# A change to a kernel

A Trainium2 kernel in raw Bass. Each change is traced through the code before it is run; then its result is given, and at the end why.

## The inputs

From the reference program:

~~~python
D_MODEL = 1024
BATCH = 1
SEQ = 1024
DEPTH = 2
DEC_BATCH = 1
DEC_SEQ = 64
PAST_LEN = 512
CHUNK = 64
QBLOCK = 128
N_BRANCH = 3
BRANCH_W = D_MODEL // 2
H_RET = 4
DV_RET = BRANCH_W // H_RET
DK_RET = DV_RET // 2
ROPE_BASE = 10000.0
H_FOX = 8
HD_FOX = BRANCH_W // H_FOX
H_GDN = 4
DK_GDN = BRANCH_W // H_GDN
DV_GDN = BRANCH_W // H_GDN
CONV_W = 4
CONV_CH = 2 * H_GDN * DK_GDN + H_GDN * DV_GDN
NORM_EPS = 1e-6
IN_SPLITS = (H_RET * DK_RET, H_RET * DK_RET, H_RET * DV_RET, BRANCH_W,
             H_FOX * HD_FOX, H_FOX * HD_FOX, H_FOX * HD_FOX, H_FOX, BRANCH_W,
             H_GDN * DK_GDN, H_GDN * DK_GDN, H_GDN * DV_GDN, H_GDN, H_GDN, BRANCH_W,
             N_BRANCH * D_MODEL)
IN_W = sum(IN_SPLITS)
kernel_name = 'hybrid_stream_encoder_step'
_drawn_inputs = setup_inputs
def setup_inputs(seed: int = 0) -> dict:
    key = jax.random.key(seed)
    ks = jax.random.split(key, 24)
    f32 = jnp.float32
    def nrm(k, shape, s):
        return jax.random.normal(k, shape, f32) * s
    dt = jnp.exp(jax.random.uniform(ks[15], (DEPTH, H_GDN), f32, np.log(1e-3), np.log(1e-1)))
    return {
        'x_prompt': nrm(ks[0], (BATCH, SEQ, D_MODEL), 1.0),
        'x_sample': nrm(ks[1], (DEC_BATCH, DEC_SEQ, D_MODEL), 1.0),
        'c_prompt': nrm(ks[2], (BATCH, D_MODEL), 1.0),
        'c_sample': nrm(ks[3], (DEC_BATCH, D_MODEL), 1.0),
        'cache_fox_k': nrm(ks[4], (DEPTH, DEC_BATCH, H_FOX, PAST_LEN, HD_FOX), 1.0),
        'cache_fox_v': nrm(ks[5], (DEPTH, DEC_BATCH, H_FOX, PAST_LEN, HD_FOX), 1.0),
        'cache_fox_logf': jax.nn.log_sigmoid(3.0 + nrm(ks[6], (DEPTH, DEC_BATCH, H_FOX, PAST_LEN), 1.0)),
        'state_ret': nrm(ks[7], (DEPTH, DEC_BATCH, H_RET, DK_RET, DV_RET), 1.0),
        'state_gdn': nrm(ks[8], (DEPTH, DEC_BATCH, H_GDN, DK_GDN, DV_GDN), 0.1),
        'state_gdn_conv': nrm(ks[9], (DEPTH, DEC_BATCH, CONV_W - 1, CONV_CH), 1.0),
        'norm_w': 1.0 + nrm(ks[10], (DEPTH, D_MODEL), 0.1),
        'ada_w': nrm(ks[11], (DEPTH, D_MODEL, 3 * D_MODEL), 0.5 * D_MODEL ** -0.5),
        'ada_b': nrm(ks[12], (DEPTH, 3 * D_MODEL), 0.02),
        'w_in': nrm(ks[13], (DEPTH, D_MODEL, IN_W), D_MODEL ** -0.5),
        'fox_f_bias': jax.random.uniform(ks[14], (DEPTH, H_FOX), f32, 1.0, 5.0),
        'gdn_a_log': jnp.log(jax.random.uniform(ks[16], (DEPTH, H_GDN), f32, 1.0, 16.0)),
        'gdn_dt_bias': dt + jnp.log(-jnp.expm1(-dt)),
        'gdn_conv_w': nrm(ks[17], (DEPTH, CONV_W, CONV_CH), CONV_W ** -0.5),
        'ret_norm_w': 1.0 + nrm(ks[18], (DEPTH, BRANCH_W), 0.1),
        'gdn_norm_w': 1.0 + nrm(ks[19], (DEPTH, DV_GDN), 0.1),
        'w_branch': nrm(ks[20], (DEPTH, N_BRANCH, BRANCH_W, D_MODEL), BRANCH_W ** -0.5),
        'w_out': nrm(ks[21], (DEPTH, D_MODEL, D_MODEL), D_MODEL ** -0.5),
        'final_norm_w': 1.0 + nrm(ks[22], (D_MODEL,), 0.1),
    }
def setup_inputs(seed=0):
    import zlib
    import numpy as np
    out = dict(_drawn_inputs(seed))
    spreads = {}
    factors = {'cache_fox_k': 5.094,
     'cache_fox_v': 3.835,
     'cache_fox_logf': 8.0,
     'ret_norm_w': 3.648,
     'gdn_norm_w': 3.593}
    for name, (base, spread) in spreads.items():
        noise = np.random.default_rng([zlib.crc32(name.encode()), seed]).standard_normal(out[name].shape)
        drawn = base * np.exp(spread * noise) if base else spread * noise
        out[name] = jnp.asarray(drawn.astype(out[name].dtype))
    for name, factor in factors.items():
        out[name] = (out[name] * factor).astype(out[name].dtype)
    return out
~~~

## The kernel

This version passes the check below. Parts that the changes do not touch are left out, as marked.

~~~python
from contextlib import ExitStack
import numpy as np
import concourse.bass as bass
from concourse import mybir
F32 = mybir.dt.float32
F32R = mybir.dt.float32r
ALU = mybir.AluOpType
ACT = mybir.ActivationFunctionType
AXX = mybir.AxisListType.X
P = 128
D = 1024
DEPTH = 2
SEQ = 1024
DEC = 64
PAST = 512
TOK = SEQ + DEC
NTILE = SEQ // P + 1
PADTOK = NTILE * P
SEGS = [(0, 364), (364, 364), (728, TOK - 728)]
STREAMS = [(0, 512), (512, 512), (SEQ, DEC)]
KC = D // P
EPS = 1e-6
N_BLOCKS = 77
FKEYS = SEQ + PAST + DEC
# ... lines 25 to 27 left out
PIECES = [(3, 0, SEQ), (UW - DEC, SEQ, DEC)]
RAW_SEGS = [[(3, 0, 364)], [(367, 0, 364)], [(731, 0, SEQ - 728), (UW - DEC, SEQ - 728, DEC)]]
LEVELS = [2, 4, 8, 16, 32, 64]
GAMMA = [1.0 - 2.0 ** (-5.0 - h) for h in range(4)]
# ... lines 32 to 38 stand in the diff
        same = (i[:, None] // (2 * s)) == (i[None, :] // (2 * s))
        lev.append((same & ((i[:, None] // s) % 2 == 0) & ((i[None, :] // s) % 2 == 1)).astype(float))
    causal = np.where(i[None, :] > i[:, None], 1e30, 0.0)
# ... lines 42 to 48 stand in the diff
    ang = (inv.astype(np.float32)[:, None] * pos[None, :]).astype(np.float32)
    cos = np.cos(ang.astype(np.float64))
    sin = np.sin(ang.astype(np.float64))
    rot = np.stack([np.tile(cos, (4, 1)), np.concatenate([-sin, sin, -sin, sin])], axis=1)
    ret = []
    for g in range(2):
        gam = GAMMA[2 * g:2 * g + 2]
        dist = np.abs(i[:, None] - i[None, :])
        seen = (i[:, None] // 64) <= (i[None, :] // 64)
        dt = np.concatenate([np.where(seen, 0.125 * x ** dist, 0.0) for x in gam], axis=1)
        per = np.repeat(gam, 64)
        dq = per[:, None] ** (i[None, :] + 1)
        kd = 0.125 * per[None, :] ** (P - 1 - i)[:, None]
        kds = 0.125 * per[None, :] ** np.maximum(DEC - 1 - i, 0)[:, None]
        dc = np.stack([per ** P, per ** DEC], axis=1)
        ret.append(np.concatenate([dt, dq, kd, kds, dc], axis=1))
    f = np.float32
    return masks.astype(f), rot.astype(f), np.stack(ret).astype(f)
RETC = 2 * P + P + 2 * P + 2
def build(nc, A, O):
    with ExitStack() as ctx:
        def sb(name, shape, dt=F32):
            return ctx.enter_context(nc.sbuf_tensor("sb_" + name, shape, dt))
        sems = []
        def sem(name):
            s = ctx.enter_context(nc.semaphore(name))
            sems.append(s)
            return s
# ... lines 77 to 79 left out
        raw_qk = sb("raw_qk", [P, 2, UW])
        masks = sb("masks", [P, 13, P])
        cT = sb("cT", [P, KC, 2])
        consts = sb("consts", [P, 4])
# ... lines 84 to 90 stand in the diff
        def scratch(name, shape):
            return nc.dram_tensor("scratch_" + name, shape, F32, kind="Internal").ap()
        dx = scratch("x", (KC, P, TOK))
        do = scratch("o", (12, P, TOK))
        dfk = scratch("fcum", (8, FKEYS))
        dg = scratch("g", (4, PADTOK))
        db = scratch("beta", (4, PADTOK))
        slot_loaded = [sem(f"slot_loaded_{i}") for i in range(6)]
# ... lines 99 to 101 left out
        params_loaded = sem("params_loaded")
# ... lines 103 to 108 left out
        proj_done = sem("proj_done")
        evacuated = sem("evacuated")
        bank_ready = sem("bank_ready")
        act_took = sem("act_took")
        dve_took = sem("dve_took")
        stored = sem("stored")
        act_step = sem("act_step")
        dve_step = sem("dve_step")
        squares = sem("squares")
        squares_used = sem("squares_used")
        roots = sem("roots")
# ... lines 120 to 124 left out
        tap_done = sem("tap_done")
        conv_done = sem("conv_done")
        silu_done = sem("silu_done")
        normed = sem("normed")
        decays = sem("decays")
        exps = sem("exps")
        level_mask = sem("level_mask")
        level_x = sem("level_x")
        state_ready = sem("state_ready")
        chain_pe = sem("chain_pe")
        rhs_ready = sem("rhs_ready")
        upd_ready = sem("upd_ready")
        out_pe = sem("out_pe")
# ... lines 138 to 143 stand in the diff
        scaled = sem("scaled")
        gate_pe = sem("gate_pe")
        cleared = sem("cleared")
        nums = [s.num for s in sems]
        clear = range(min(nums), max(nums) + 1)
        assert len(clear) == len(sems)
        def barrier():
            nc.multi_engine_barrier(list(nc.engines), sems_to_clear=clear)
        def ln_chain(eng, ins, count, s):
            count[0] += 1
            ins.then_inc(s, 1)
            eng.wait_ge(s, count[0])
        class Ring:
            def __init__(self, owners, first, banks):
                self.owners, self.first, self.banks = owners, first, banks
            def bank(self, n):
                return self.first + n % self.banks
            def acquire(self, pe, n):
                m = n - self.banks
                if m >= 0 and not isinstance(self.owners[m], str):
                    pe.wait_ge(*self.owners[m])
                elif m >= 0:
                    who = self.owners[m]
                    pe.wait_ge(act_took if who == "act" else dve_took,
                               sum(o == who for o in self.owners[:m + 1]))
# ... lines 169 to 172 left out
        def project(pe, e, first_bank, banks, slot, done=None, src=None, after=None):
            for s, (a, w) in enumerate(SEGS):
                if e + s >= banks:
                    pe.wait_ge(evacuated, e + s - banks + 1)
                for k in range(KC):
                    if after is not None and s == 0:
                        pe.wait_ge(after, k + 1)
                    mm = three(pe, ps[:, first_bank + (e + s) % banks, 0:w], ws[:, slot, 0, k, :],
# ... lines 181 to 190 left out
        def turns(gen, n):
            for _ in range(n):
                next(gen, None)
        def take(act, e, first_bank, banks, dst, func=ACT.Copy):
# ... lines 195 to 197 left out
        def take_into(act, e, s, first_bank, banks, buf):
            act.wait_ge(proj_done, e + 1)
            for u, c, w in RAW_SEGS[s]:
                ins = act.activation(buf[:, u:u + w], ps[:, first_bank + e % banks, c:c + w], ACT.Copy)
            ins.then_inc(evacuated, 1)
        def take_raw(act, e, e0, first_bank, banks):
            x, s = divmod(e - e0, 3)
            take_into(act, e, s, first_bank, banks, raw_qk[:, x, :])
        def split_block(pool, slot, to, n):
            pool.tensor_copy(ws[:, to, 0], wraw[:, slot]).then_inc(split_hi, 1)
            pool.wait_ge(split_hi, n)
            pool.tensor_tensor(ws[:, to, 1], wraw[:, slot], ws[:, to, 0].bitcast(F32), ALU.subtract)\
                .then_inc(split_ready, 1)
        def split_blocks(pool, last_entry):
            nb = len(last_entry)
            for b in range(2, nb + 2):
                pool.wait_ge(proj_done, last_entry[b - 2])
                if b >= nb:
                    pool.wait_ge(slot_loaded[b - nb], 16)
                split_block(pool, b % nb, b % 2, b - 1)
# ... lines 218 to 225 left out
        def sum_features(pe, ring, n, sq):
            for s, (a, w) in enumerate(SEGS):
                ring.acquire(pe, n + s)
                pe.matmul(ps[:, ring.bank(n + s), 0:w], ones, sq[:, a:a + w],
                          start=True, stop=True).then_inc(bank_ready, 1)
# ... lines 231 to 234 left out
        def Q4(ap):
            return ap.rearrange("p (t c) -> p t c", c=P)
        def tiles_of(mask):
            return mask.unsqueeze(1).to_broadcast([P, NTILE, P])
        G3 = [(0, 4), (4, 4), (8, 1)]
# ... lines 240 to 399 left out
                    def link(ins):
                        ln_chain(dve, ins, st, dve_step)
# ... lines 402 to 464 left out
        def root_pair(act, ring, n, r):
            for s, (a, w) in enumerate(SEGS):
                act.wait_ge(bank_ready, n + s + 1)
                act.activation(r[:, a:a + w], ps[:, ring.bank(n + s), 0:w], ACT.Sqrt, bias=eps_c,
                               scale=1.0 / P).then_inc(act_took, 1)
        def finish_head(dve, link, need, raw, r, w_col, z):
            dve.wait_ge(act_took, need)
            link(dve.reciprocal(r, r))
            link(dve.scalar_tensor_tensor(raw, raw, w_col, r, ALU.mult, ALU.mult))
            dve.tensor_tensor(z, z, raw, ALU.mult).then_inc(out_done, 1)
        def retention_group(L, g, ph):
            work = ph.enter_context(nc.sbuf_tensor("sb_ret", [P, 13 * PADTOK + 11 * P + RETC + 8 + 4096], F32))
            def slab(i):
                return work[:, i * PADTOK:(i + 1) * PADTOK]
# ... lines 479 to 611 left out
                    def taken(m):
                        if m < 6:
                            a, w = SEGS[m % 3]
                            take(act, 5 + m, B0, NB, zs[m // 3][:, a:a + w], ACT.Silu)
                        else:
                            take_raw(act, 5 + m, 11, B0, NB)
# ... lines 618 to 629 left out
                    def square(h):
                        act.wait_ge(act_took, 3 * (h + 1))
                        act.activation(sq, raw[h], ACT.Square).then_inc(squares, 1)
# ... lines 633 to 658 left out
                    def link(ins):
                        ln_chain(dve, ins, st, dve_step)
# ... lines 661 to 714 left out
        def fox_group(L, g, ph):
# ... lines 716 to 720 left out
            V = work[:, at:at + 13 * P].rearrange("p (t c) -> p t c", c=P)
# ... lines 722 to 728 left out
            PT = work[:, at:at + 2048].rearrange("p (b c) -> p b c", b=2)
# ... lines 730 to 757 left out
            with nc.Block() as block:
# ... lines 759 to 860 left out
                    def taken(m):
                        if m < 3:
                            a, w = SEGS[m]
                            take(act, 3 + m, B0, NB, zs[:, a:a + w], ACT.Silu)
                        else:
                            take_raw(act, 3 + m, 6, B0, NB)
# ... lines 867 to 877 left out
                def _(dve):
                    st = [0]
                    def link(ins):
                        ln_chain(dve, ins, st, dve_step)
                    def maxima(s):
# ... lines 883 to 890 left out
                        src = ps[0:rows, 2 * (s % 2):2 * (s % 2) + 2, :].rearrange("p b c -> p (b c)")
# ... lines 892 to 917 left out
                    for s, (t, h) in enumerate(steps):
# ... lines 919 to 924 left out
                        for c in range(0, len(blk), 4):
                            part = blk[c:c + 4]
                            n = entry[("p", s, c // 4)]
                            full = sum(1 for b in part if b[1] == P)
                            dve.wait_ge(bank_ready, n + 1)
                            src = ps[:, 4 + n % 2, 0:P * len(part)].rearrange("p (b c) -> p b c", c=P)
                            dst = PT[:, s % 2, P * c:P * (c + len(part))].rearrange("p (b c) -> p b c", c=P)
                            if full:
                                ins = dve.tensor_copy(dst[:, 0:full, 0:rows], src[:, 0:full, 0:rows])
                            else:
                                ins = dve.tensor_copy(dst[0:DEC, 0, 0:rows], src[0:DEC, 0, 0:rows])
                            ins.then_inc(dve_took, 1)
# ... lines 937 to 939 left out
                        link(dve.reciprocal(mx[0:rows, s, 4:5], mx[0:rows, s, 3:4]))
                        n = entry[("v", s)]
                        dve.wait_ge(bank_ready, n + 1)
                        dve.tensor_scalar(otok[0:rows, t % 2, 64 * h:64 * h + 64], ps[0:rows, 4 + n % 2, 0:64],
                                          mx[0:rows, s, 4:5], None, ALU.mult).then_inc(dve_took, 1)
                    keep(8)
                    dve.wait_ge(dve_took, entry[("o", 8)] + 1)
                    dve.wait_ge(evacuated, 6)
# ... lines 948 to 994 stand in the diff
                    for x in range(3):
                        sp.dma_start(ub[x][:, 3 + SEQ:6 + SEQ], row("hist", gi * 3 + x)).then_inc(hist_loaded, 16)
                    sp.dma_start(cw, row("cwT", gi)).then_inc(params_loaded, 16)
                    sp.dma_start(nw, row("gnwT", L)).then_inc(params_loaded, 16)
                    sp.dma_start(Grow, dg[bass.ds(g, 1), :].rearrange("a c -> (a c)").partition_broadcast(P))\
                        .then_inc(params_loaded, 16)
                    sp.dma_start(brow, db[bass.ds(g, 1), :].rearrange("a c -> (a c)").partition_broadcast(P))\
                        .then_inc(params_loaded, 16)
                    with nc.allow_non_contiguous_dma(reason="a small turn of gates"):
                        sp.dma_start(gcol, dg[bass.ds(g, 1), :].rearrange("a (t p) -> (a p) t", p=P))\
                            .then_inc(params_loaded, 16)
                        sp.dma_start(bcol, db[bass.ds(g, 1), :].rearrange("a (t p) -> (a p) t", p=P))\
                            .then_inc(params_loaded, 16)
                    sp.dma_start(S[:, 2, :], row("sgdn", gi)).then_inc(params_loaded, 16)
                    for x in range(3):
                        if x == 2:
                            sp.wait_ge(evacuated, 3)
                        sp.dma_start(row("p_conv", gi * 3 + x), ub[x][:, SEQ:SEQ + 3]).then_inc(stored, 16)
                        sp.dma_start(row("s_conv", gi * 3 + x), ub[x][:, UW - 3:UW]).then_inc(stored, 16)
                    reload_weights(sp, L * N_BLOCKS + 31 + g * 4 + 4, 4)
# ... lines 1015 to 1027 stand in the diff
                        pass
                    fill = blocks(pe, [(3, 1), (6, 2), (9, 3)], B0, NB)
                    def turn(first, src):
                        for n, (t, c) in enumerate(G3):
                            ring.acquire(pe, first + n)
                            for j in range(c):
# ... lines 1034 to 1091 stand in the diff
                        pe.matmul(ps[:, 2, 0:P], Q4(Kd)[:, t, :], Ui, start=True, stop=True)\
# ... lines 1093 to 1103 stand in the diff
                        for u, a, w in ((0, 0, SEQ), (3 + SEQ, SEQ, DEC)):
# ... lines 1105 to 1175 stand in the diff
                    def link(ins):
                        ln_chain(dve, ins, st, dve_step)
                    dve.memset(ub[2][:, 0:3], 0.0).then_inc(cleared, 1)
                    dve.memset(S[:, 1, :], 0.0).then_inc(cleared, 1)
                    dve.memset(qT[:, TOK:PADTOK], 0.0).then_inc(cleared, 1)
                    dve.memset(kT[:, TOK:PADTOK], 0.0).then_inc(cleared, 1)
                    dve.memset(vT[:, TOK:PADTOK], 0.0).then_inc(cleared, 1)
# ... lines 1183 to 1191 stand in the diff
                                                               cw[:, 4 * x + j:4 * x + j + 1], c[:, b:b + w],
# ... lines 1193 to 1265 stand in the diff
                                                 ALU.mult, ALU.add).then_inc(rhs_ready, 1)
                        dve.wait_ge(chain_pe, 3 * i + 2)
                        if i >= 4:
                            dve.wait_ge(out_pe, i - 3)
                        dve.tensor_copy(Ui, ps[:, 1, 0:P]).then_inc(upd_ready, 1)
                        src = S[:, 2 if t == 8 else t % 2, :]
                        dst = S[:, 2 if t == 8 else (t + 1) % 2, :]
                        dve.wait_ge(chain_pe, 3 * i + 3)
                        if t == 8:
# ... lines 1275 to 1284 stand in the diff
            work = ph.enter_context(nc.sbuf_tensor("sb_merged", [P, KC * TOK + TOK], F32))
            mg = work[:, 0:KC * TOK].rearrange("p (k t) -> p k t", k=KC)
            os = ph.enter_context(nc.sbuf_tensor("sb_o_split", [P, 2, 4, TOK], F32R))
            wbs = ph.enter_context(nc.sbuf_tensor("sb_wb_split", [P, 2, 2, 4, P], F32R))
            extra = work[:, KC * TOK:KC * TOK + TOK]
            def gate(u, s):
                if u < 2:
                    return [(raw_qk[:, u, b:b + w], c, w) for b, c, w in RAW_SEGS[s]]
                a, w = SEGS[s]
# ... lines 1294 to 1299 left out
            first = L * N_BLOCKS + 47
            with nc.Block() as block:
                @block.sync
                def _(sp):
                    def load_o(n):
                        for k in range(4):
                            sp.dma_start(os[:, 1, k, :].bitcast(F32), do[4 * n + k]).then_inc(o_loaded, 16)
                    def load_wb(u):
                        sp.dma_start(wb_raw(u), row("wbr", L * NU + u)).then_inc(branch_loaded[u % 4], 16)
                    def load_block(b):
                        sp.dma_start(wraw[:, b % 4], row("wblk", first + b)).then_inc(slot_loaded[b % 4], 16)
# ... lines 1311 to 1501 left out
    for first in (fox, gdn):
# ... lines 1503 to 1528 left out
    masks, rot, retc = shape_constants()
# ... lines 1530 to 1564 left out
    def conv(v):
        return v.reshape(DEPTH, 4, 3, P, 3).transpose(0, 4, 2, 1, 3).reshape(DEPTH, 1, 3, 1536)
# ... lines 1567 to 1573 left out
    return tuple(np.ascontiguousarray(v) for v in out)
~~~

## The check

Each version is built for the chip and then run in the instruction-level simulator with its race detector on. The run must end, and the outputs must be finite and agree with the reference within bounds. A version can fail by a data race, a semaphore race, a deadlock, NaN or inf, wrong values, a read of memory that it has not written, or a refusal by the build. The simulator fills memory that was never written with NaN and refuses most reads of bytes that still belong to an earlier tile.

## Change 1, to the kernel above

~~~diff
--- before.py
+++ after.py
@@ -32,7 +32,7 @@
 def shape_constants():
     i = np.arange(P)
     ident = np.eye(P)
-    incl = (i[:, None] <= i[None, :]).astype(float)
+    future = np.where(i[:, None] > i[None, :], 1e30, 0.0)
     strict = (i[:, None] < i[None, :]).astype(float)
     lev = []
     for s in [1] + LEVELS:
@@ -42,7 +42,7 @@
     swap = np.zeros((P, P))
     for r in range(P):
         swap[(r // 64) * 64 + (r + 32) % 64, r] = 1.0
-    masks = np.stack([ident, np.ones((P, P)), incl, strict, causal, swap] + lev, axis=1)
+    masks = np.stack([ident, np.ones((P, P)), future, strict, causal, swap] + lev, axis=1)
     half = 32
     inv = np.float32(10000.0) ** (-np.arange(half, dtype=np.float32) / np.float32(half))
     pos = np.concatenate([np.arange(SEQ), PAST + np.arange(DEC)]).astype(np.float32)
@@ -84,7 +84,7 @@
         nwT = sb("nwT", [P, KC])
         adab = sb("adab", [P, 24])
         modT = sb("modT", [P, 24, 2])
-        ident, ones, incl, strict = (masks[:, m, :] for m in range(4))
+        ident, ones, future, strict = (masks[:, m, :] for m in range(4))
         causal, swap = masks[:, 4, :], masks[:, 5, :]
         eps_c, l2_c, one_c = consts[:, 0:1], consts[:, 1:2], consts[:, 2:3]
         ps = ctx.enter_context(nc.psum_tensor("ps", [P, 8, 512], F32))
@@ -138,6 +138,8 @@
         out_took = sem("out_took")
         out_done = sem("out_done")
         scores_pe = sem("scores_pe")
+        beta_decay = sem("beta_decay")
+        norm_sums = sem("norm_sums")
         logits = sem("logits")
         probs = sem("probs")
         merged = sem("merged")
@@ -948,47 +950,45 @@
                     dve.tensor_tensor(zs, zs, oo, ALU.mult).then_inc(out_took, 1)
             barrier()
         def delta_group(L, g, ph):
-            work = ph.enter_context(nc.sbuf_tensor("sb_delta", [P, 13 * PADTOK + 1000], F32))
+            work = ph.enter_context(nc.sbuf_tensor("sb_delta", [P, 16 * PADTOK + 1000], F32))
             def slab(i):
                 return work[:, i * PADTOK:(i + 1) * PADTOK]
             ub = [raw_qk[:, 0, :], raw_qk[:, 1, :], work[:, 0:UW]]
             cv = [slab(2), slab(3), slab(4)]
             qT, kT, vT = cv
-            AT = vT
             Grow, brow, E, LT, XT, Kd, Vb = (slab(i) for i in (5, 6, 7, 8, 9, 10, 11))
-            X, T, LM = slab(6), slab(0), slab(1)
+            X, T, LM = brow, slab(0), [slab(1), slab(14)]
+            AT = slab(13)
             sq = [slab(8), slab(9)]
-            rt = [slab(10), slab(11)]
+            rt = [slab(13), slab(14)]
             raw, sqo, ro = slab(8), slab(0), slab(1)
             zs = slab(12)[:, 0:TOK]
-            at = 13 * PADTOK
+            at = 16 * PADTOK
             gcol, bcol, nbg, kdc = (work[:, at + 9 * i:at + 9 * i + 9] for i in range(4))
             at += 36
-            egl = work[:, at:at + 9]
-            at += 9
             cw, nw = work[:, at:at + 12], work[:, at + 12:at + 13]
             at += 13
-            S = work[:, 13 * 0 + at:at + 3 * P].rearrange("p (b c) -> p b c", b=3)
-            R, U = LM[:, 0:4 * P], LM[:, 4 * P:8 * P]
+            S = work[:, at:at + 3 * P].rearrange("p (b c) -> p b c", b=3)
+            R, U = slab(15)[:, 0:4 * P], slab(15)[:, 4 * P:8 * P]
             gi = L * 4 + g
-            owners = ["act"] * 6 + ["dve"] * 12
+            owners = ["act"] * 6 + ["dve"] * 6 + ["act"] * 6
             lev_first = []
-            for i in range(len(LEVELS)):
+            for s in LEVELS:
                 lev_first.append(len(owners))
-                owners += ["act"] * 3 + ["dve"] * (6 if i < len(LEVELS) - 1 else 3)
+                owners += ["act"] * 3 + ["dve"] * (6 if s == 32 else 3)
             norm_first = len(owners)
-            owners += ["act"] * 3
             ring = Ring(owners, 0, 5)
-            B0, NB = 5, 3
+            B0, NB, SUM_BANK = 5, 2, 7
+            CHAIN = [8] + list(range(8))
+            PARTS = [(0, 384), (384, 384), (768, TOK - 768)]
             def taken(who, n):
                 return sum(o == who for o in owners[:n + 1])
             def turned(n):
                 return min(n // 8, 6)
-            def level_out(eng, i, n):
-                if i < 0:
-                    eng.wait_ge(level_x, 1)
-                else:
-                    eng.wait_ge(dve_took, taken("dve", lev_first[i] + 3 + 2 * n + 1))
+            def level_entry(i, n):
+                return lev_first[i] + 3 + (2 * n if LEVELS[i] == 32 else n)
+            step_turns = [5] * 6 + [4] * 3
+            turns_before = [6 + sum(step_turns[:i]) for i in range(10)]
             with nc.Block() as block:
                 @block.sync
                 def _(sp):
@@ -1015,13 +1015,44 @@
                     sp.wait_ge(state_ready, 9)
                     sp.dma_start(row("p_gdn", gi), S[:, 0, :]).then_inc(stored, 16)
                     sp.dma_start(row("s_gdn", gi), S[:, 2, :]).then_inc(stored, 16)
-                    sp.wait_ge(out_done, 1)
-                    sp.dma_start(do[bass.ds(8 + g, 1)].rearrange("a p t -> (a p) t"), zs).then_inc(stored, 16)
-                    sp.wait_ge(stored, 144)
+                    out = do[bass.ds(8 + g, 1)].rearrange("a p t -> (a p) t")
+                    sp.wait_ge(out_done, 2)
+                    sp.dma_start(out[:, 0:768], zs[:, 0:768]).then_inc(stored, 16)
+                    sp.wait_ge(out_done, 3)
+                    sp.dma_start(out[:, 768:TOK], zs[:, 768:TOK]).then_inc(stored, 16)
+                    sp.wait_ge(stored, 160)
                     all_loaded(sp, 4)
                 @block.gpsimd
                 def _(pool):
-                    split_blocks(pool, [3, 6, 9, 12])
+                    pool.wait_ge(params_loaded, 112)
+                    pool.tensor_tensor(Q4(E), Q4(Grow), gcol.unsqueeze(2).to_broadcast([P, NTILE, P]),
+                                       ALU.subtract).then_inc(beta_decay, 1)
+                    pool.tensor_tensor(kdc.unsqueeze(2), Q4(Grow)[:, :, P - 1:P], gcol.unsqueeze(2),
+                                       ALU.subtract)
+                    pool.wait_ge(beta_decay, 1)
+                    pool.tensor_tensor(Q4(E), Q4(E), tiles_of(future), ALU.subtract).then_inc(decays, 1)
+                    pool.tensor_tensor(Q4(brow), Q4(brow), tiles_of(strict), ALU.mult).then_inc(beta_decay, 1)
+                    pool.wait_ge(proj_done, 3)
+                    split_block(pool, 2, 0, 1)
+                    pool.wait_ge(exps, 1)
+                    pool.wait_ge(beta_decay, 2)
+                    pool.tensor_tensor(brow, brow, E, ALU.mult).then_inc(beta_decay, 1)
+                    pool.wait_ge(proj_done, 6)
+                    split_block(pool, 3, 1, 2)
+                    pool.wait_ge(dve_took, 3)
+                    for i in range(len(LEVELS)):
+                        if i >= 2:
+                            pool.wait_ge(bank_ready, lev_first[i - 2] + 3)
+                        pool.tensor_tensor(Q4(LM[i % 2]), Q4(LT), tiles_of(masks[:, 7 + i, :]), ALU.mult)\
+                            .then_inc(level_mask, 1)
+                        if i == 1:
+                            pool.wait_ge(bank_ready, 12)
+                            pool.wait_ge(exps, 3)
+                            pool.tensor_tensor(qT, qT, Grow, ALU.mult).then_inc(decays, 1)
+                    for i in range(2):
+                        pool.wait_ge(slot_loaded[i], 16)
+                        pool.wait_ge(proj_done, 9 + 3 * i)
+                        split_block(pool, i, i, 3 + i)
                 @block.tensor
                 def _(pe):
                     for _ in project(pe, 0, B0, NB, 0):
@@ -1034,58 +1065,73 @@
                                 mm = pe.transpose(ps[:, ring.bank(first + n), P * j:P * j + P],
                                                   Q4(src)[:, t + j, :], ident)
                             mm.then_inc(bank_ready, 1)
-                    def products(first, lhs, rhs, group):
-                        n, (t, c) = group, G3[group]
-                        ring.acquire(pe, first + n)
+                    def products(e, lhs, rhs, n):
+                        t, c = G3[n]
+                        ring.acquire(pe, e)
                         for j in range(c):
-                            mm = pe.matmul(ps[:, ring.bank(first + n), P * j:P * j + P],
+                            mm = pe.matmul(ps[:, ring.bank(e), P * j:P * j + P],
                                            Q4(lhs)[:, t + j, :], Q4(rhs)[:, t + j, :], start=True, stop=True)
                         mm.then_inc(bank_ready, 1)
-                    for x in range(2):
-                        turns(fill, 8)
-                        pe.wait_ge(squares, x + 1)
-                        sum_features(pe, ring, 3 * x, sq[x])
-                    turns(fill, 8)
+                    def part_sums(p):
+                        a, w = PARTS[p]
+                        pe.wait_ge(squares, 3 + p)
+                        if p:
+                            pe.wait_ge(roots, p)
+                        pe.matmul(ps[:, SUM_BANK, 0:w], ones, sqo[:, a:a + w], start=True, stop=True)\
+                            .then_inc(norm_sums, 1)
+                    turns(fill, 4)
+                    pe.wait_ge(squares, 1)
+                    sum_features(pe, ring, 0, sq[1])
+                    turns(fill, 6)
+                    pe.wait_ge(squares, 2)
+                    sum_features(pe, ring, 3, sq[0])
+                    turns(fill, 6)
+                    pe.wait_ge(normed, 1)
+                    for n in range(3):
+                        products(6 + n, kT, kT, n)
+                    turns(fill, 4)
+                    pe.wait_ge(normed, 2)
+                    for n in range(3):
+                        products(9 + n, kT, qT, n)
+                    turns(fill, 4)
+                    turn(12, kT)
                     pe.wait_ge(silu_done, 3)
-                    turn(6, vT)
-                    pe.wait_ge(normed, 2)
-                    turn(9, kT)
-                    for n in range(3):
-                        products(12, kT, kT, n)
-                    for n in range(3):
-                        products(15, kT, qT, n)
+                    turn(15, vT)
                     for i in range(len(LEVELS)):
-                        f = lev_first[i]
                         pe.wait_ge(level_mask, i + 1)
                         for n in range(3):
-                            level_out(pe, i - 1, n)
-                            products(f, LM, X, n)
-                        turns(fill, 2)
+                            if i and LEVELS[i - 1] == 32:
+                                pe.wait_ge(dve_took, taken("dve", level_entry(i - 1, n) + 1))
+                            else:
+                                pe.wait_ge(level_x, 3 * i + n + 1)
+                            products(lev_first[i] + n, LM[i % 2], X, n)
+                        turns(fill, 1)
                         for n in range(3):
-                            pe.wait_ge(act_took, taken("act", f + n))
-                            products(f + 3 + (n if i < len(LEVELS) - 1 else 0), T, XT, n)
-                            if i < len(LEVELS) - 1:
-                                products(f + 4 + n, XT, T, n)
-                        turns(fill, 1)
+                            pe.wait_ge(act_took, taken("act", lev_first[i] + n))
+                            products(level_entry(i, n), T, XT, n)
+                            if LEVELS[i] == 32:
+                                products(level_entry(i, n) + 1, XT, T, n)
                     pe.wait_ge(act_took, taken("act", norm_first - 1))
                     pe.wait_ge(dve_took, taken("dve", norm_first - 1))
-                    pe.wait_ge(decays, 3)
-                    for i, t in enumerate([8] + list(range(8))):
+                    pe.wait_ge(decays, 2)
+                    for i, t in enumerate(CHAIN):
                         src = S[:, 2 if t == 8 else t % 2, :]
                         if i:
                             pe.wait_ge(state_ready, i)
                         else:
                             pe.wait_ge(params_loaded, 112)
-                        pe.wait_ge(cleared, 6)
+                            pe.wait_ge(cleared, 6)
                         pe.matmul(ps[:, 0, 0:P], Q4(kT)[:, t, :], src, start=True, stop=True)\
                             .then_inc(chain_pe, 1)
-                        turns(fill, 1)
+                        turns(fill, 2)
                         pe.wait_ge(rhs_ready, i + 1)
                         pe.matmul(ps[:, 1, 0:P], Q4(XT)[:, t, :], R[:, P * (i % 4):P * (i % 4) + P],
                                   start=True, stop=True).then_inc(chain_pe, 1)
                         if i >= 2:
                             pe.wait_ge(out_took, i - 1)
                         pe.matmul(ps[:, 3 + i % 2, 0:P], src, Q4(qT)[:, t, :], start=True, stop=False)
+                        if i in (5, 8):
+                            part_sums(i // 7)
                         turns(fill, 1)
                         pe.wait_ge(upd_ready, i + 1)
                         Ui = U[:, P * (i % 4):P * (i % 4) + P]
@@ -1093,11 +1139,8 @@
                             .then_inc(chain_pe, 1)
                         pe.matmul(ps[:, 3 + i % 2, 0:P], Ui, Q4(AT)[:, t, :], start=False, stop=True)\
                             .then_inc(out_pe, 1)
-                        turns(fill, 1)
-                    turns(fill, 72)
-                    pe.wait_ge(squares, 3)
-                    pe.wait_ge(state_ready, 9)
-                    sum_features(pe, ring, norm_first, sqo)
+                        turns(fill, step_turns[i] - 3)
+                    part_sums(2)
                 @block.scalar
                 def _(act):
                     def tap(x):
@@ -1105,71 +1148,87 @@
                             ins = act.activation(cv[x][:, a:a + w], ub[x][:, u:u + w], ACT.Copy,
                                                  scale=cw[:, 4 * x:4 * x + 1])
                         ins.then_inc(tap_done, 1)
-                    def silu(x):
-                        act.wait_ge(conv_done, x + 1)
+                    def silu(x, n):
+                        act.wait_ge(conv_done, n)
                         act.activation(cv[x][:, 0:TOK], cv[x][:, 0:TOK], ACT.Silu).then_inc(silu_done, 1)
-                    def square(x):
-                        act.wait_ge(silu_done, x + 1)
+                    def square(x, n):
+                        act.wait_ge(silu_done, n)
                         act.activation(sq[x][:, 0:TOK], cv[x][:, 0:TOK], ACT.Square).then_inc(squares, 1)
                     def z(s):
                         a, w = SEGS[s]
                         take(act, 3 + s, B0, NB, zs[:, a:a + w], ACT.Silu)
+                    def roots_of(x, first):
+                        for s, (a, w) in enumerate(SEGS):
+                            act.wait_ge(bank_ready, first + s + 1)
+                            act.activation(rt[x][:, a:a + w], ps[:, ring.bank(first + s), 0:w], ACT.Sqrt,
+                                           bias=l2_c if x == 0 else eps_c,
+                                           scale=float(P) if x == 0 else 1.0).then_inc(act_took, 1)
+                    def tiles_out(dst, first, col):
+                        for n, (t, c) in enumerate(G3):
+                            act.wait_ge(bank_ready, first + n + 1)
+                            for j in range(c):
+                                ins = act.activation(Q4(dst)[:, t + j, :],
+                                                     ps[:, ring.bank(first + n), P * j:P * j + P],
+                                                     ACT.Copy, scale=col[:, t + j:t + j + 1])
+                            ins.then_inc(act_took, 1)
+                    def part_square(p):
+                        a, w = PARTS[p]
+                        act.wait_ge(out_took, (4, 7, 9)[p])
+                        act.activation(sqo[:, a:a + w], raw[:, a:a + w], ACT.Square).then_inc(squares, 1)
+                    def part_root(p):
+                        a, w = PARTS[p]
+                        act.wait_ge(norm_sums, p + 1)
+                        act.activation(ro[:, a:a + w], ps[:, SUM_BANK, 0:w], ACT.Sqrt, bias=eps_c,
+                                       scale=1.0 / P).then_inc(roots, 1)
                     act.wait_ge(hist_loaded, 48)
                     act.wait_ge(params_loaded, 112)
+                    tap(1)
                     tap(0)
-                    tap(1)
-                    for s in range(3):
+                    for s in range(2):
                         take_into(act, s, s, B0, NB, ub[2])
+                    silu(1, 1)
+                    square(1, 1)
+                    take_into(act, 2, 2, B0, NB, ub[2])
                     act.wait_ge(evacuated, 3)
                     act.wait_ge(cleared, 6)
                     tap(2)
-                    silu(0)
-                    square(0)
-                    z(0)
-                    silu(1)
-                    square(1)
-                    z(1)
-                    def roots_of(x):
-                        for s, (a, w) in enumerate(SEGS):
-                            n = 3 * x + s
-                            act.wait_ge(bank_ready, n + 1)
-                            act.activation(rt[x][:, a:a + w], ps[:, ring.bank(n), 0:w], ACT.Sqrt,
-                                           bias=l2_c if x == 0 else eps_c,
-                                           scale=float(P) if x == 0 else 1.0).then_inc(act_took, 1)
-                    roots_of(0)
-                    roots_of(1)
-                    z(2)
-                    silu(2)
+                    silu(0, 2)
+                    square(0, 2)
+                    roots_of(1, 0)
+                    roots_of(0, 3)
                     act.wait_ge(decays, 1)
                     act.activation(E, E, ACT.Exp).then_inc(exps, 1)
                     act.activation(kdc, kdc, ACT.Exp).then_inc(exps, 1)
                     act.activation(Grow, Grow, ACT.Exp).then_inc(exps, 1)
                     act.activation(gcol, gcol, ACT.Exp).then_inc(exps, 1)
+                    z(0)
+                    z(1)
+                    silu(2, 3)
+                    z(2)
+                    act.wait_ge(exps, 2)
+                    tiles_out(Kd, 12, kdc)
+                    tiles_out(Vb, 15, bcol)
+                    act.wait_ge(stored, 96)
                     for i in range(len(LEVELS)):
-                        if i == 0:
-                            act.wait_ge(conv_done, 3)
-                            act.wait_ge(stored, 96)
                         for n, (t, c) in enumerate(G3):
                             e = lev_first[i] + n
                             act.wait_ge(bank_ready, e + 1)
                             act.activation(Q4(T)[:, t:t + c, :], Q4(ps[:, ring.bank(e), 0:P * c]), ACT.Copy)\
                                 .then_inc(act_took, 1)
+                    for i, t in enumerate(CHAIN):
+                        act.wait_ge(out_pe, i + 1)
+                        act.activation(Q4(raw)[:, t, :], ps[:, 3 + i % 2, 0:P], ACT.Copy).then_inc(out_took, 1)
+                        if i in (3, 6):
+                            part_square(i // 5)
+                        if i == 5:
+                            part_root(0)
+                        if i == 8:
+                            part_square(2)
+                            part_root(1)
+                            part_root(2)
                         for m in range(6):
-                            if turned(3 * (i - 1) + 2) <= m < turned(3 * i + 2):
+                            if (turned(turns_before[i]) if i else 0) <= m < turned(turns_before[i + 1]):
                                 take_raw(act, 6 + m, 6, B0, NB)
-                    for i, t in enumerate([8] + list(range(8))):
-                        act.wait_ge(out_pe, i + 1)
-                        if i == 0:
-                            act.wait_ge(level_mask, len(LEVELS))
-                        act.activation(Q4(raw)[:, t, :], ps[:, 3 + i % 2, 0:P], ACT.Copy).then_inc(out_took, 1)
-                        for m in range(6):
-                            if turned(18 + 3 * i if i else 17) <= m < turned(18 + 3 * (i + 1)):
-                                take_raw(act, 6 + m, 6, B0, NB)
-                    for m in range(turned(45), 6):
-                        take_raw(act, 6 + m, 6, B0, NB)
-                    act.wait_ge(out_took, 9)
-                    act.activation(sqo, raw, ACT.Square).then_inc(squares, 1)
-                    root_pair(act, ring, norm_first, ro)
                 @block.vector
                 def _(dve):
                     st = [0]
@@ -1183,9 +1242,9 @@
                     dve.memset(S[:, 0, :], 0.0).then_inc(cleared, 1)
                     dve.wait_ge(cleared, 6)
                     dve.wait_ge(params_loaded, 112)
-                    def conv(x):
+                    def conv(x, n):
                         u, c = ub[x], cv[x]
-                        dve.wait_ge(tap_done, x + 1)
+                        dve.wait_ge(tap_done, n)
                         for j in range(1, 4):
                             for a, b, w in ((0, 0, SEQ), (3 + SEQ, SEQ, DEC)):
                                 ins = dve.scalar_tensor_tensor(c[:, b:b + w], u[:, a + j:a + j + w],
@@ -1193,73 +1252,60 @@
                                                                ALU.mult, ALU.add)
                             if j == 3:
                                 ins.then_inc(conv_done, 1)
-                                dve.wait_ge(conv_done, x + 1)
                             else:
                                 link(ins)
-                    conv(0)
-                    conv(1)
-                    link(dve.tensor_tensor(Q4(E), Q4(Grow), gcol.unsqueeze(2).to_broadcast([P, NTILE, P]),
-                                           ALU.subtract))
-                    link(dve.tensor_tensor(kdc.unsqueeze(2), Q4(Grow)[:, :, P - 1:P], gcol.unsqueeze(2),
-                                           ALU.subtract))
-                    dve.tensor_scalar(E, E, 0.0, None, ALU.min).then_inc(decays, 1)
-                    conv(2)
-                    for x in range(2):
-                        dve.wait_ge(act_took, 3 * (x + 1))
+                    conv(1, 1)
+                    conv(0, 2)
+                    conv(2, 3)
+                    for n, x in enumerate((1, 0)):
+                        dve.wait_ge(act_took, 3 * (n + 1))
                         r = rt[x][:, 0:TOK]
                         link(dve.reciprocal(r, r))
                         dve.tensor_tensor(cv[x][:, 0:TOK], cv[x][:, 0:TOK], r, ALU.mult).then_inc(normed, 1)
-                        dve.wait_ge(normed, x + 1)
+                    dve.wait_ge(beta_decay, 3)
                     for n, (t, c) in enumerate(G3):
+                        a, w = P * t, P * c
                         dve.wait_ge(bank_ready, 7 + n)
-                        dve.tensor_tensor(Q4(Vb)[:, t:t + c, :], Q4(ps[:, ring.bank(6 + n), 0:P * c]),
-                                          bcol[:, t:t + c].unsqueeze(2).to_broadcast([P, c, P]), ALU.mult)\
-                            .then_inc(dve_took, 1)
-                    dve.wait_ge(exps, 4)
-                    link(dve.tensor_tensor(Q4(E), Q4(E), incl.unsqueeze(1).to_broadcast([P, NTILE, P]), ALU.mult))
-                    link(dve.tensor_copy(egl.unsqueeze(2), Q4(Grow)[:, :, P - 1:P]))
-                    link(dve.scalar_tensor_tensor(nbg, bcol, -1.0, gcol, ALU.mult, ALU.mult))
+                        dve.tensor_tensor(LT[:, a:a + w], ps[:, ring.bank(6 + n), 0:w], brow[:, a:a + w],
+                                          ALU.mult).then_inc(dve_took, 1)
+                        dve.wait_ge(dve_took, n + 1)
+                        link(dve.tensor_tensor(Q4(XT)[:, t:t + c, :], Q4(LT)[:, t:t + c, :],
+                                               masks[:, 6, :].unsqueeze(1).to_broadcast([P, c, P]), ALU.mult))
+                        link(dve.tensor_tensor(Q4(XT)[:, t:t + c, :],
+                                               ident.unsqueeze(1).to_broadcast([P, c, P]),
+                                               Q4(XT)[:, t:t + c, :], ALU.subtract))
+                        dve.transpose(X[:, a:a + w], XT[:, a:a + w]).then_inc(level_x, 1)
                     for n, (t, c) in enumerate(G3):
                         dve.wait_ge(bank_ready, 10 + n)
-                        dve.tensor_tensor(Q4(Kd)[:, t:t + c, :], Q4(ps[:, ring.bank(9 + n), 0:P * c]),
-                                          kdc[:, t:t + c].unsqueeze(2).to_broadcast([P, c, P]), ALU.mult)\
-                            .then_inc(dve_took, 1)
-                    link(dve.tensor_tensor(Q4(brow), Q4(brow), strict.unsqueeze(1).to_broadcast([P, NTILE, P]),
-                                           ALU.mult))
-                    for x, dst in enumerate((LT, AT)):
+                        dve.tensor_tensor(Q4(AT)[:, t:t + c, :], Q4(ps[:, ring.bank(9 + n), 0:P * c]),
+                                          Q4(E)[:, t:t + c, :], ALU.mult).then_inc(dve_took, 1)
+                    dve.wait_ge(exps, 4)
+                    link(dve.scalar_tensor_tensor(nbg, bcol, -1.0, gcol, ALU.mult, ALU.mult))
+                    for i, half in enumerate(LEVELS):
                         for n, (t, c) in enumerate(G3):
-                            e = 12 + 3 * x + n
-                            dve.wait_ge(bank_ready, e + 1)
-                            dve.tensor_tensor(Q4(dst)[:, t:t + c, :], Q4(ps[:, ring.bank(e), 0:P * c]),
-                                              Q4(E)[:, t:t + c, :], ALU.mult).then_inc(dve_took, 1)
-                    dve.wait_ge(dve_took, taken("dve", 17))
-                    link(dve.tensor_tensor(LT, LT, brow, ALU.mult))
-                    link(dve.tensor_tensor(Q4(XT), Q4(LT), masks[:, 6, :].unsqueeze(1).to_broadcast([P, NTILE, P]),
-                                           ALU.mult))
-                    link(dve.tensor_tensor(Q4(XT), ident.unsqueeze(1).to_broadcast([P, NTILE, P]), Q4(XT),
-                                           ALU.subtract))
-                    dve.transpose(X, XT).then_inc(level_x, 1)
-                    dve.tensor_tensor(qT, qT, Grow, ALU.mult).then_inc(decays, 2)
-                    for i in range(len(LEVELS)):
-                        f = lev_first[i]
-                        if i:
-                            dve.wait_ge(bank_ready, lev_first[i - 1] + 3)
-                        dve.tensor_tensor(Q4(LM), Q4(LT),
-                                          masks[:, 7 + i, :].unsqueeze(1).to_broadcast([P, NTILE, P]),
-                                          ALU.mult).then_inc(level_mask, 1)
-                        last = i == len(LEVELS) - 1
-                        for n, (t, c) in enumerate(G3):
-                            e = f + 3 + (n if last else 2 * n)
-                            dve.wait_ge(bank_ready, e + (1 if last else 2))
-                            ins = dve.tensor_tensor(Q4(XT)[:, t:t + c, :], Q4(XT)[:, t:t + c, :],
-                                                    Q4(ps[:, ring.bank(e), 0:P * c]), ALU.subtract)
-                            ins.then_inc(dve_took, 1)
-                            if not last:
-                                ins = dve.tensor_tensor(Q4(X)[:, t:t + c, :], Q4(X)[:, t:t + c, :],
-                                                        Q4(ps[:, ring.bank(e + 1), 0:P * c]), ALU.subtract)
-                                ins.then_inc(dve_took, 1)
-                        dve.wait_ge(dve_took, taken("dve", f + (5 if last else 8)))
-                    for i, t in enumerate([8] + list(range(8))):
+                            e, a, w = level_entry(i, n), P * t, P * c
+                            dve.wait_ge(bank_ready, e + (2 if half == 32 else 1))
+                            dve.tensor_tensor(XT[:, a:a + w], XT[:, a:a + w], ps[:, ring.bank(e), 0:w],
+                                              ALU.subtract).then_inc(dve_took, 1)
+                            dve.wait_ge(dve_took, taken("dve", e))
+                            if half < 32:
+                                dve.transpose(X[:, a:a + w], XT[:, a:a + w]).then_inc(level_x, 1)
+                            elif half == 32:
+                                dve.wait_ge(level_x, 3 * i + n + 1)
+                                dve.tensor_tensor(X[:, a:a + w], X[:, a:a + w], ps[:, ring.bank(e + 1), 0:w],
+                                                  ALU.subtract).then_inc(dve_took, 1)
+                    dve.wait_ge(dve_took, taken("dve", norm_first - 1))
+                    def finish(p, step):
+                        a, w = PARTS[p]
+                        r, o, gate = ro[:, a:a + w], raw[:, a:a + w], zs[:, a:a + w]
+                        if step == 0:
+                            dve.wait_ge(roots, p + 1)
+                            link(dve.reciprocal(r, r))
+                        elif step == 1:
+                            link(dve.scalar_tensor_tensor(o, o, nw, r, ALU.mult, ALU.mult))
+                        else:
+                            dve.tensor_tensor(gate, gate, o, ALU.mult).then_inc(out_done, 1)
+                    for i, t in enumerate(CHAIN):
                         Ri, Ui = (b[:, P * (i % 4):P * (i % 4) + P] for b in (R, U))
                         dve.wait_ge(chain_pe, 3 * i + 1)
                         dve.scalar_tensor_tensor(Ri, ps[:, 0, 0:P], nbg[:, t:t + 1], Q4(Vb)[:, t, :],
@@ -1275,10 +1321,15 @@
                             dve.wait_ge(out_pe, 1)
                         elif i >= 2:
                             dve.wait_ge(out_pe, i)
-                        dve.scalar_tensor_tensor(dst, src, egl[:, t:t + 1], ps[:, 2, 0:P], ALU.mult, ALU.add)\
-                            .then_inc(state_ready, 1)
+                        dve.scalar_tensor_tensor(dst, src, Q4(Grow)[:, t, P - 1:P], ps[:, 2, 0:P],
+                                                 ALU.mult, ALU.add).then_inc(state_ready, 1)
                         dve.wait_ge(state_ready, i + 1)
-                    finish_head(dve, link, taken("act", norm_first + 2), raw[:, 0:TOK], ro[:, 0:TOK], nw, zs)
+                        if i in (6, 7):
+                            finish(0, i - 6)
+                    finish(0, 2)
+                    for p in (1, 2):
+                        for step in range(3):
+                            finish(p, step)
             barrier()
         def merge(L, ph):
             NU = 24
~~~

### Trace

1. Hunks in order.
- `masks[:,2]` goes from `incl` to `future` (1e30 where p > c), and the name changes with it.
- New semaphores are `beta_decay` and `norm_sums`.
- `sb_delta` has 16 slabs: AT and `rt[0]` on slab 13, `LM[1]` and `rt[1]` on 14, R/U on 15, X on brow, `egl` gone.
- The ring owners change, projection gets banks 5–6, and bank 7 holds the norm sums.
- The output store is split in two, with `stored` 160.
- Pool builds E, kdc, brow, LM and the scaled qT.
- PE is reordered and counts turns differently. ACT evacuates Kd and Vb and does the norm in parts.
- DVE gets X by transpose below half = 32 and finishes in parts.

2. Space. 16·1152 + 1000 = 19432 floats. `sb_ret` is 13·1152 + 11·128 + 642 + 8 + 4096 = 21130 floats, so the larger scope is elsewhere. The tail uses 36 + 13 + 384 = 433 of 1000.

3. Can E overflow without the `min`? For p > c the difference minus 1e30 gives exp = 0. For p ≤ c it is a cumulative log decay minus an earlier one, not above 0. Pad columns of tile 8 matter: `Grow[:, t, P-1]` is the decay of the whole tile for t = 8 in both versions, so the pad must carry the final total. The lines that fill `dg` are left out. No overflow follows from the printed ones.

4. Pool start. E is written with `beta_decay` 1, and Pool waits for it before the in-place subtract. The `kdc` write carries no increment, yet ACT reads kdc after `decays` 1, carried by the next Pool instruction. The Trainium skill's GPSIMD page has each core start instruction N+1 after its share of N, with completion needing all eight cores, so `decays` 1 implies kdc has landed. ACT overwrites Grow and gcol only after that wait. brow is multiplied by strict (2), then waits `exps` 1 and `beta_decay` 2, then gives 3; DVE waits 3. Operands are all SBUF, legal for Pool.

5. Sums and roots. Convolution and tap order is 1, 0, 2, with n = 1, 2, 3 matching everywhere. `sq[1]` feeds entries 0–2 and `sq[0]` entries 3–5; `roots_of(1, 0)` and `roots_of(0, 3)` agree. DVE writes LT over `sq[0]` only after `bank_ready` 7, past all sums. rt[0] becomes AT by DVE itself, later and behind DVE's own waits on `dve_took`, which cover its read of rt[0]; rt[1] becomes LM[1] after Pool's `dve_took` 3. The removed self-wait on `conv_done` guarded no later DVE read of that buffer before ACT's silu and root chain.

6. X shares brow. Group 0 reads `brow[:, 0:512]` into LT, waits `dve_took` 1, links two XT steps, then transposes into X[0:512]. Group 1 reads columns 512–1023, untouched. Last group: 1024–1151. Nothing else reads brow.

7. Is the 32×32 transpose enough? Before half 2 the blocks are 2 wide; after half 16 they are 32 wide, so block transposition is the full transpose. At half 32 blocks become 64, and the code uses `products(..., XT, T, n)` with DVE waiting `e + 2`, so XT is not changed under the second product. Half 64 needs no X afterwards.

8. Level counts. level_first is 18, 24, 30, 36, 42, 51; norm_first 57. `level_x` rises 3 initially, then 3 for each of four levels, total 15. Level i = 4 needs 13–15; i = 5 uses `dve_took`. T is rewritten after a later PE entry, LM[i%2] after `lev_first[i-2] + 3`. Entries appear in PE order, and each owner increments in ring order: act 0–5, 12–17, then levels; dve 6–11, then levels.

9. qT. Pool scales it after `bank_ready` 12 (kT·qT products finished) and `exps` 3; PE waits `decays` 2. Closed.

10. Projection with two banks. Turns are 4+6+6+4+4 = 24, levels 6, chain 5·6 + 4·3 = 42: 72 in all. The yield lines are left out; eight turns per segment is what `turned` implies. Entry 5 begins at turn 17, needing z(0), and ACT needs only six `bank_ready` and `decays` 1 before it. In the chain turns_before is 6, 11, 16, 21, 26, 31, 36, 40, 44, 48, so raw takes 0–5 fall at ACT steps 0, 1, 3, 5, 6, 8. Entry 8 (raw 2) at raw turn 17, step 2, needs take 0; raw 3 at turn 25, step 3, needs take 1; raw 4 at turn 33, step 5, needs take 2 (step 3); raw 5 at turn 41, step 7, needs take 3 (step 5). Each is earlier: no cycle.

11. Weight splits: Pool waits proj_done 3, 6, 9, 12, with split_hi 1–4, the same schedule as `split_blocks`. The `proj_done` 6 wait precedes the masks, but PE reaches turn 24 before needing any mask.

12. Norm parts. Chain order 8, 0, 1, 2 fills columns 0–383 by i = 3 (`out_took` 4), tiles 3–5 by i = 6 (7), the rest by i = 8 (9). PE step 5 waits squares 3, given at ACT step 3; ACT step 5 waits norm_sums 1. PE step 8 waits squares 4 and roots 1. `part_sums(2)` waits squares 5 and roots 2, which ACT gives before waiting norm_sums 3. Bank 7 is rewritten only after roots.

13. Slab reuse there. The removed `level_mask` wait protected LT under raw; PE waits level_mask 6 before the chain, and ACT waits out_pe 1, so the order carries over. sqo lies on T, ro on LM[0], both last read before the chain. ACT waits `stored` 96 before writing T over ub[2], and silu(2, 3) already waited conv_done 3.

14. Finish. DVE step 6 waits roots 1, from ACT step 5, needing out_pe 6 only. Part 0 of raw was squared before its root. out_done 2 covers zs[0:768], 3 the tail; stores number 6+2+2 = 10, i.e. 160.

15. Weighing. No certain fault appears. The riskiest new access is X written over brow group by group, closed by `dve.wait_ge(dve_took, n + 1)` and disjoint columns; next is the tight bank-5/6 schedule, whose counts close. Residual doubt lies in left-out users of mask 2 and pad values. A pass is expected.

Verdict before the run: it passes the check (chance of passing: 82 in 100).

### Result

The version passed the check.

## Why change 1 passed

A near version failed with a data race:

~~~text
RaceCondition: Single-core race (core 0)
WRITE(sb_delta) without proper synchronization with prior op READ(sb_delta) which is PE instruction #3901, but this WRITE is only synchronized with PE instructions through #3900.
Prior Instruction I-3752 :  PE Matmult wait:S[dve_took]>=18 out=[dt.float32@ps_set+512:[[4096, 128], [1, 128]]] in=[dt.float32@sb_delta_set:[[19432, 128], [1, 128]], dt.float32@sb_delta_set+10368:[[19432, 128], [1, 128]]] start_tensor_calc=True stop_tensor_calc=True tile_size=(128, 128) tile_position=(0, 0) 
[cut]
~~~

From that version to this one:

~~~diff
--- before.py
+++ after.py
@@ -1285,5 +1285,5 @@
                         for n, (t, c) in enumerate(G3):
                             e, a, w = level_entry(i, n), P * t, P * c
-                            dve.wait_ge(bank_ready, e + 1)
+                            dve.wait_ge(bank_ready, e + (2 if half == 32 else 1))
                             dve.tensor_tensor(XT[:, a:a + w], XT[:, a:a + w], ps[:, ring.bank(e), 0:w],
                                               ALU.subtract).then_inc(dve_took, 1)
@@ -1292,5 +1292,4 @@
                                 dve.transpose(X[:, a:a + w], XT[:, a:a + w]).then_inc(level_x, 1)
                             elif half == 32:
-                                dve.wait_ge(bank_ready, e + 2)
                                 dve.wait_ge(level_x, 3 * i + n + 1)
                                 dve.tensor_tensor(X[:, a:a + w], X[:, a:a + w], ps[:, ring.bank(e + 1), 0:w],
~~~

The easiest place to break is the level with half = 32. There PE issues two products per group: `products(level_entry(i, n), T, XT, n)`, then `products(level_entry(i, n) + 1, XT, T, n)`. Both read XT, and DVE then subtracts into XT in place. `dve.wait_ge(bank_ready, e + (2 if half == 32 else 1))` holds that write until both are done.

The near version waited `e + 1` before the XT write and `e + 2` only before the X write. Its message fits exactly. `lev_first` for half = 32 is 42, so the first group uses entries 45 and 46. Entry 46 lies in bank 1, the printed `ps_set+512`. Its acquire looks back to entry 41, the eighteenth "dve" owner, the printed `dve_took` >= 18. Offset 0 is T, and 10368 = 9·1152 is XT. So I-3752 is a matmul of the second product, still reading XT. The writing instruction is cut from the message; it is likely the XT subtraction.

The rule comes from the code and the message: a semaphore count orders only the reads up to the instruction that raises it. At the other levels one product reads XT, so `e + 1` suffices.

On a chip. No chip run of this version is shown, and a pass in the simulator leaves that open.

The trace in hindsight. The forecast was right. Step 7 decided it: it named the second product and the `e + 2` wait, which the near version had only before the X write. Step 15 ranked X over brow as riskier, but that place closes too.

Two "only" claims are false, without effect. Step 10: "ACT needs only six `bank_ready` and `decays` 1 before it"; ACT also waits `conv_done` 1 and 2, `evacuated` 3, `cleared` 6 and, inside `take_into`, `proj_done` 1 to 3. Step 14: "needing out_pe 6 only"; `part_root(0)` also waits `norm_sums` 1, which PE gives after `squares` 3. Step 6's "Nothing else reads brow" is too broad as well: Pool reads brow when it multiplies it by strict and by E, but both come no later than `beta_decay` 3, for which DVE waits.

Step 3 (pad values of `dg`) and step 10 (eight turns per segment) rested on left-out lines. The pass settles both doubts for the check.

To carry over. When an in-place update follows several PE products, list every product that reads the buffer being overwritten, and check that the wait before the first write counts the last of them, not just the product whose result is consumed.
